# A change to a kernel

A Trainium2 kernel in raw Bass. Each change is traced through the code before it is run; then its result is given, and at the end why.

## The inputs

From the reference program:

~~~python
D_MODEL = 2048
BATCH = 1
SEQ = 256
DEPTH = 2
MIX_WIDTH = D_MODEL
MLSTM_WIDTH = MIX_WIDTH // 2
MLSTM_HEADS = 4
MLSTM_DV = MLSTM_WIDTH // MLSTM_HEADS
MLSTM_DK = MLSTM_DV // 2
MLSTM_CHUNK = 64
POOL_WIDTH = MIX_WIDTH - MLSTM_WIDTH
POOL_WINDOWS = (2, 4, 8, 16)
POOL_GROUP = POOL_WIDTH // len(POOL_WINDOWS)
EVEN_SIZES = (MLSTM_HEADS * MLSTM_DK, MLSTM_HEADS * MLSTM_DK, MLSTM_WIDTH, MLSTM_WIDTH, MLSTM_HEADS, MLSTM_HEADS, POOL_WIDTH)
EVEN_IN = sum(EVEN_SIZES)
GLA_HEADS = 4
GLA_DK_TOTAL = D_MODEL // 2
GLA_DV_TOTAL = D_MODEL
GLA_DK = GLA_DK_TOTAL // GLA_HEADS
GLA_DV = GLA_DV_TOTAL // GLA_HEADS
GLA_GATE_RANK = 16
GLA_TAU = 16.0
GLA_CHUNK = 32
ODD_SIZES = (GLA_DK_TOTAL, GLA_DK_TOTAL, GLA_DV_TOTAL, GLA_DV_TOTAL, GLA_GATE_RANK)
ODD_IN = sum(ODD_SIZES)
PEER_KEYS = 128
PEER_EXPERTS = PEER_KEYS * PEER_KEYS
PEER_HEADS = 8
PEER_QDIM = 256
PEER_HALF = PEER_QDIM // 2
PEER_TOPK = 16
PEER_BLOCK = 128
N_EVEN = (DEPTH + 1) // 2
N_ODD = DEPTH // 2
def setup_inputs(seed: int = 0) -> dict:
    key = jax.random.key(seed)
    ks = jax.random.split(key, 21)
    f32 = jnp.float32
    def nrm(k, shape, std):
        return jax.random.normal(k, shape, f32) * std
    def gain(k, shape):
        return 1.0 + 0.02 * jax.random.normal(k, shape, f32)
    return {
        'x': jax.random.normal(ks[0], (BATCH, SEQ, D_MODEL), f32),
        'e_norm': gain(ks[1], (N_EVEN, D_MODEL)),
        'e_w_in': nrm(ks[2], (N_EVEN, D_MODEL, EVEN_IN), D_MODEL ** -0.5),
        'e_b_igate': nrm(ks[3], (N_EVEN, MLSTM_HEADS), 0.1),
        'e_b_fgate': 3.0 + nrm(ks[4], (N_EVEN, MLSTM_HEADS), 0.5),
        'e_head_gain': gain(ks[5], (N_EVEN, MLSTM_WIDTH)),
        'e_w_pool': nrm(ks[6], (N_EVEN, len(POOL_WINDOWS), POOL_GROUP, POOL_GROUP), POOL_GROUP ** -0.5),
        'e_pool_scale': gain(ks[7], (N_EVEN, POOL_WIDTH)),
        'e_w_out': nrm(ks[8], (N_EVEN, MIX_WIDTH, D_MODEL), MIX_WIDTH ** -0.5),
        'o_norm': gain(ks[9], (N_ODD, D_MODEL)),
        'o_w_in': nrm(ks[10], (N_ODD, D_MODEL, ODD_IN), D_MODEL ** -0.5),
        'o_w_gate': nrm(ks[11], (N_ODD, GLA_GATE_RANK, GLA_DK_TOTAL), GLA_GATE_RANK ** -0.5),
        'o_b_gate': nrm(ks[12], (N_ODD, GLA_DK_TOTAL), 0.1),
        'o_head_gain': gain(ks[13], (N_ODD, GLA_DV_TOTAL)),
        'o_w_out': nrm(ks[14], (N_ODD, GLA_DV_TOTAL, D_MODEL), GLA_DV_TOTAL ** -0.5),
        'f_norm': gain(ks[15], (DEPTH, D_MODEL)),
        'f_w_q': nrm(ks[16], (DEPTH, D_MODEL, PEER_HEADS * PEER_QDIM), D_MODEL ** -0.5),
        'f_sub_keys': nrm(ks[17], (DEPTH, PEER_HEADS, 2, PEER_KEYS, PEER_HALF), PEER_HALF ** -0.5),
        'f_u': nrm(ks[18], (DEPTH, PEER_EXPERTS, D_MODEL), D_MODEL ** -0.5),
        'f_v': nrm(ks[19], (DEPTH, PEER_EXPERTS, D_MODEL), PEER_HEADS ** -0.5),
        'final_norm': gain(ks[20], (D_MODEL,)),
    }
def setup_inputs(seed=0):
    import zlib
    import numpy as np
    out = dict(_drawn_inputs(seed))
    spreads = {}
    factors = {'e_b_igate': 200.0, 'o_head_gain': 28.488, 'final_norm': 23.652}
    for name, (base, spread) in spreads.items():
        noise = np.random.default_rng([zlib.crc32(name.encode()), seed]).standard_normal(out[name].shape)
        drawn = base * np.exp(spread * noise) if base else spread * noise
        out[name] = jnp.asarray(drawn.astype(out[name].dtype))
    for name, factor in factors.items():
        out[name] = (out[name] * factor).astype(out[name].dtype)
    return out
~~~

## The kernel

This version passes the check below. Parts that the changes do not touch are left out, as marked.

~~~python
from contextlib import ExitStack
import concourse.bass as bass
import numpy as np
from concourse import mybir
F32 = mybir.dt.float32
F32R = mybir.dt.float32r
BF16 = mybir.dt.bfloat16
U32 = mybir.dt.uint32
ALU = mybir.AluOpType
ACT = mybir.ActivationFunctionType
AX = mybir.AxisListType
P = 128
D = 2048
T = 256
TB = T // P
KB = D // P
# ... lines 17 to 25 left out
N_KEYS = 128
# ... lines 27 to 29 left out
U_TURNS = N_KEYS // 4
# ... lines 31 to 38 left out
BACK_PIECE = KB * T // BACK
GAIN_PIECES = 8
GAIN_FROM = 5
V_TURN = 8
# ... lines 43 to 47 left out
SLAB = 1024
RING = 4
# ... lines 50 to 79 left out
def decoder_kernel(nc, x_in, dense0, dense1, u0, u1, v_tab, keys, gains, last_gain, gates_in, w_pool, inv_count,
                   w_glow, w_gate, out):
    ctx = ExitStack()
    with ctx:
        def sb(name, shape, dt=F32):
            return ctx.enter_context(nc.sbuf_tensor(name, shape, dt))
        def S(name):
            return ctx.enter_context(nc.semaphore(name))
# ... lines 88 to 90 left out
        act_hi_t = sb("act_hi_t", [P, KB, T], F32R)
        act_lo_t = sb("act_lo_t", [P, KB, T], F32R)
        ring_base = nc.sbuf_base
        w_raw = sb("w_raw", [P, RING, SLAB])
        w_lo = nc.alloc_sbuf_tensor_at("w_lo", [P, RING, SLAB], F32R, offset=ring_base)
        w_hi = sb("w_hi", [P, RING, SLAB], F32R)
# ... lines 97 to 117 left out
        ps = ctx.enter_context(nc.psum_tensor("ps", [P, 8, 512], F32))
# ... lines 119 to 126 left out
        s_hi = S("s_hi")
        s_lo = S("s_lo")
        s_used = S("s_used")
# ... lines 130 to 139 left out
        s_ahi = S("s_ahi")
        s_alo = S("s_alo")
# ... lines 142 to 197 left out
        s_u_ps = S("s_u_ps")
# ... lines 199 to 201 left out
        s_mix = S("s_mix")
        s_chi = S("s_chi")
        s_clo = S("s_clo")
# ... lines 205 to 210 left out
        V_BANKS = ((2, 7), (0, 1))
# ... lines 212 to 226 left out
        def bank(b, n=512, k=None):
            a = ps[:, b, 0:n]
            return a if k is None else a.rearrange("p (k t) -> p k t", k=k)
# ... lines 230 to 242 left out
        OUT_BANKS = {0: ((2, 7), (0, 3)), 1: ((2, 7), (0, 1))}
# ... lines 244 to 256 left out
        def gb_piece(c, b, k):
            n = P * T
            q, half = k // 2, k % 2
# ... lines 260 to 272 left out
        def lin(turn, m, a):
            return turn * m + a if isinstance(turn, int) else turn[0] * (3 * m) + (turn[1] * m + a)
# ... lines 275 to 278 left out
        def u_bank(turn, tb):
            return 4 + (2 * fixed(turn) + tb) % 3
        UPRIGHT = 7
        FILL = {("h", 0): 0, ("y", 0): 1, ("k", 0): 2, ("h", 1): 3, ("y", 1): 4, ("k", 1): 5}
        block = ctx.enter_context(nc.Block())
        @block.sync
        def _(sp):
# ... lines 286 to 288 left out
            def load(slot, n, src, wait=True):
                if wait:
                    sp.wait_ge(s_used, n - (RING - 1))
                sp.dma_start(w_raw[:, slot, :], src).then_inc(s_landed[slot], 16)
            for layer, (dense, u) in enumerate(((dense0, u0), (dense1, u1))):
                n0 = SLAB0["qk", layer]
                def fill(c):
# ... lines 296 to 317 left out
                def shuffle(j, b, k):
                    if k == 0:
                        sp.wait_ge(s_mix, j * 2 + (2 * U_TURNS * layer + 2))
# ... lines 321 to 370 left out
        def _(pool):
# ... lines 372 to 409 left out
            def whole(fill):
                for c in range(CHUNKS):
                    pool.wait_ge(s_alo, KB * fill + 2 * c + 2)
                    pool.tensor_tensor(at(HT + 512 * c, 512, 2), act_hi_t[:, 2 * c:2 * c + 2, :].bitcast(F32),
                                       act_lo_t[:, 2 * c:2 * c + 2, :].bitcast(F32), ALU.add).then_inc(s_h, 1)
            def tiles(o, j0, shift=0):
                return at(o, 8 * E_PW, 8)[:, j0:8, E_PAD - shift:E_PAD - shift + T]
            pool.wait_ge(s_used, 1)
# ... lines 418 to 421 left out
            pool.wait_ge(s_used, 8)
            pool.dma_start(at(E_WPOOL, 2048), w_pool).then_inc(s_consts, 16)
            pool.wait_ge(s_used, 12)
            pool.dma_start(at(E_ICNT, 1024), inv_count).then_inc(s_consts, 16)
            pool.wait_ge(s_used, 16)
# ... lines 427 to 468 left out
            for layer in range(2):
# ... lines 470 to 475 left out
                for c in range(PIECES):
                    pool.wait_ge(s_used, SLAB0["wq", layer] + 3 * c + 1)
                    pool.dma_start(spill[:, PIECE * c:PIECE * (c + 1)], at(XT + PIECE * c, PIECE)).then_inc(s_spill, 16)
                pool.wait_ge(s_spill, 16 * PIECES * (layer + 1))
                pool.wait_ge(s_filled, 16 * U_TURNS * (layer + 1))
# ... lines 481 to 497 left out
                def weights(c, k):
                    pool.wait_ge(s_used, vbase + 8 * (c - 2) + k)
                    if k == 0:
                        pool.wait_ge(s_weighted, U_TURNS * layer + c - 1)
                    dst, src = gb_piece(c, c % 2, k)
                    pool.dma_start(dst, src).then_inc(s_gb[c % 2], 16)
                def back(c):
                    piece = slice(BACK_PIECE * c, BACK_PIECE * (c + 1))
                    pool.wait_ge(s_used, vbase + 2 * KB + RING + 12 * c)
                    pool.dma_start(at(XT + BACK_PIECE * c, BACK_PIECE), spill[:, piece]).then_inc(s_reload, 16)
                def norm_weights(g):
                    w = D // GAIN_PIECES
                    pool.wait_ge(s_used, vbase + 2 * KB + RING + 12 * (g + GAIN_FROM) + 6)
# ... lines 511 to 520 left out
                if layer == 0:
                    pool.wait_ge(s_weighted, U_TURNS)
                    pool.memset(gb[:, 0, :], 0.0).then_inc(s_zero, 1)
                if layer == 0:
                    pool.wait_ge(s_used, SLAB0["qk", 1])
# ... lines 526 to 529 left out
        def _(act):
# ... lines 531 to 536 left out
            def hi(slot, n):
                act.wait_ge(s_landed[slot], (n // RING + 1) * 16 if isinstance(n, int) else (n - slot) * 4 + 16)
                act.activation(w_hi[:, slot, :], w_raw[:, slot, :], ACT.Copy).then_inc(s_hi, 1)
# ... lines 540 to 573 left out
            def block_to(name, layer, o, func=ACT.Copy, width=T, skip=0, scale=1.0, hi_part=None):
                n0 = SLAB0[name, layer]
                turnwise = [0]
                def evac(b):
# ... lines 578 to 584 left out
                    act.wait_ge(s_used, b * 2 + (n0 + 2))
                    act.activation(dst, bank(par, T), func, scale=scale).then_inc(s_evac, 1)
                return evac
            def v_groups(layer, ngroups, o, row):
                n0 = SLAB0["v", layer]
                for g in range(ngroups):
# ... lines 591 to 598 left out
                    def evac(g=g):
                        act.wait_ge(s_used, n0 + 8 * g + 8)
# ... lines 601 to 626 left out
            def turned_hi(k, js=range(KB)):
                for j in js:
                    if j % 4 == 0:
                        act.wait_ge(s_turned, TB * KB * k + KB + j + 4)
                    act.activation(act_hi_t[:, j, :].rearrange("p (b t) -> p b t", b=TB), turned(j), ACT.Copy,
                                   scale=gain[:, G_NORM[k] + j:G_NORM[k] + j + 1]).then_inc(s_ahi, 1)
# ... lines 633 to 652 left out
            def chunk_hi(c):
                act.activation(act_hi_t[:, 2 * c:2 * c + 2, :], at(HT + 512 * c, 512, 2), ACT.Copy).then_inc(s_ahi, 2)
            def even():
# ... lines 656 to 711 left out
                act.wait_ge(s_used, SLAB0["out", 0] - 1)
# ... lines 713 to 721 left out
            def odd():
                deviations(2, 4)
                norm(2, SLAB0["qk", 1])
                def gl_copy():
                    act.wait_ge(s_gl_ps, 1)
                    act.activation(big[0:G_RANK, O_GLT:O_GLT + T], ps[0:G_RANK, 7, 0:T], ACT.Copy).then_inc(s_gl, 1)
# ... lines 728 to 766 left out
                def v_evac(g):
                    act.wait_ge(s_used, SLAB0["v", 1] + 8 * g + 8)
# ... lines 769 to 776 left out
                for g in range(G_HEADS):
                    for q in range(8):
                        if g == G_HEADS - 1 and q == 5:
                            act.wait_ge(s_used, SLAB0["out", 1] - 2)
# ... lines 781 to 804 left out
            def experts(layer):
# ... lines 806 to 809 left out
                def q_evac(b):
# ... lines 811 to 815 left out
                    act.wait_ge(s_used, b * 2 + (qbase + 2))
                    if not (isinstance(b, int) and b < 2 and layer == 0):
                        act.wait_ge(s_sc_ps, b + 16 * layer)
                    act.activation(at(K_QS + T * par, T), bank(par, T), ACT.Copy).then_inc(s_evac, 1)
                s_turn = [0]
                def sc_save(q):
                    if isinstance(q, int):
# ... lines 823 to 826 left out
                        act.activation(sc[:, :, head, par, :], bank(2 + par, T, TB), ACT.Copy).then_inc(s_sc, 1)
                    else:
# ... lines 829 to 833 left out
                        act.activation(dst, bank(2 + par, T, TB), ACT.Copy).then_inc(s_sc, 1)
# ... lines 835 to 837 left out
                def gelu(i, tb, shuffled=False):
                    if tb == 0:
                        act.wait_ge(s_u_ps, lin(i, 1, U_TURNS * layer + 1))
                    else:
                        act.wait_ge(s_used, lin(i, 8, ubase + 8))
# ... lines 843 to 845 left out
                    elif not (isinstance(m, int) and m == 0):
                        act.wait_ge(s_mix, m)
# ... lines 848 to 851 left out
                    else:
                        act.activation(stage[:, :], bank(u_bank(i, tb)), ACT.Gelu).then_inc(s_gelu, 1)
# ... lines 854 to 872 left out
                def c_hi(i, q, buf):
                    act.activation(act_hi_t[:, buf, :].rearrange("p (b a f) -> p b a f", b=TB, a=QUADS),
                                   expert_block(i, q), ACT.Copy).then_inc(s_chi, 1)
                last = U_TURNS - 1
                hi(0, vbase)
                act.wait_ge(s_weighted, U_TURNS * layer + 1)
                act.wait_ge(s_used, vbase - 7)
# ... lines 880 to 886 left out
                def v_blocks(i, blocks):
                    for q in blocks:
                        hi(2 * q % 4, i * 2 * V_TURN + (vbase + 2 * q))
                        if q % 4 == 0:
                            act.wait_ge(s_weighted, i * 2 + (U_TURNS * layer + q // 4 + 1))
                        c_hi(i, q, q)
                        hi(2 * q % 4 + 1, i * 2 * V_TURN + (vbase + 2 * q + 1))
                v_blocks(0, range(2, V_TURN))
                root_table()
                act.wait_ge(s_mix, 2 * U_TURNS * (layer + 1))
# ... lines 897 to 900 left out
                for s in range(8):
                    hi(s % 4, vbase + 2 * N_KEYS - 8 + s)
                    if s == 0:
                        act.wait_ge(s_weighted, U_TURNS * (layer + 1))
# ... lines 905 to 920 left out
        def _(dve):
# ... lines 922 to 926 left out
            def lo(slot, n):
                dve.wait_ge(s_hi, n + 1)
                dve.tensor_tensor(w_lo[:, slot, :], w_raw[:, slot, :], w_hi[:, slot, :].bitcast(F32),
                                  ALU.subtract).then_inc(s_lo, 1)
# ... lines 931 to 944 left out
            def residual(layer, first=RING):
                n0 = SLAB0["out", layer]
                for s in range(first, 32):
                    lo(s % RING, n0 + s)
                    if s % 8 == 3:
                        g = s // 8 - 1
                        dve.wait_ge(s_used, n0 + 8 * g + 8)
# ... lines 952 to 955 left out
                for tb in range(TB):
                    if tb == 0:
                        dve.wait_ge(s_ypart, 4 * layer + 1)
                    else:
                        dve.wait_ge(s_used, n0 + 32)
                    dve.tensor_tensor(xs(tb, 3), xs(tb, 3), bank(OUT_BANKS[layer][1][tb]), ALU.add).then_inc(s_xadd, 1)
# ... lines 962 to 972 left out
            def turned_lo(k, fill, js=range(KB)):
                for j in js:
                    if j % 4 == 0:
                        dve.wait_ge(s_ahi, KB * fill + j + 4)
                    dve.scalar_tensor_tensor(out=act_lo_t[:, j, :].rearrange("p (b t) -> p b t", b=TB), in0=turned(j),
                                             scalar=gain[:, G_NORM[k] + j:G_NORM[k] + j + 1],
                                             in1=act_hi_t[:, j, :].bitcast(F32).rearrange("p (b t) -> p b t", b=TB),
                                             op0=ALU.mult, op1=ALU.subtract).then_inc(s_alo, 1)
# ... lines 981 to 984 left out
            def chunk_lo(fill, c):
                dve.wait_ge(s_ahi, KB * fill + 2 * c + 2)
                dve.tensor_tensor(act_lo_t[:, 2 * c:2 * c + 2, :], at(HT + 512 * c, 512, 2),
                                  act_hi_t[:, 2 * c:2 * c + 2, :].bitcast(F32), ALU.subtract).then_inc(s_alo, 2)
# ... lines 989 to 1090 left out
            def odd():
# ... lines 1092 to 1104 left out
                def cleared():
                    dve.wait_ge(s_ahi, KB * (FILL["h", 1] + 1))
# ... lines 1107 to 1248 left out
            def experts(layer):
                norm(2 * layer + 1, FILL["k", layer], SLAB0["wq", layer])
                ubase = SLAB0["u", layer]
                def mix(tb):
                    dve.wait_ge(s_upright, TB * layer + tb + 1)
                    dve.tensor_copy(whole_turn(U_TURNS - 1)[:, :, tb],
                                    bank(UPRIGHT).rearrange("p (q a f) -> p q a f", q=4, a=QUADS)).then_inc(s_mix, 1)
                def weigh(c, b):
                    if isinstance(c, int) and c == U_TURNS - 1:
                        dve.wait_ge(s_mix, 2 * U_TURNS * (layer + 1))
# ... lines 1259 to 1262 left out
                    else:
                        dve.wait_ge(s_gb[b], c * (8 * GB_PIECES) + (16 * (U_TURNS // 2 - 1) * layer - 8 * b) * GB_PIECES)
                    rows = big[:, c * CHUNK:(c + 1) * CHUNK] if isinstance(c, int) else big[:, bass.ds(c * CHUNK, CHUNK)]
# ... lines 1266 to 1268 left out
                def turn_quads(i, tb, b):
                    dve.wait_ge(s_gelu, i * 2 + (2 * U_TURNS * layer + tb + 1))
                    if tb == 0 and isinstance(i, int) and i == SHUFFLED - 1:
                        for half in range(TB):
                            dve.wait_ge(s_scattered[half], 16 * TOPK * HEADS * (layer + 1))
                    elif tb == 0 and not (isinstance(i, int) and i < 2 and layer == 0):
                        dve.wait_ge(s_shuffled[b], i * 128 + (256 * SHUFFLES[b] * layer - 128 * b))
                    dve.transpose(quads_of(i, b)[:, tb, :], stage[:, :]).then_inc(s_mix, 1)
                def topk_turn(item, n0, slabs, counts, turn=None, beside=None):
# ... lines 1278 to 1280 left out
                    for s, some in zip(slabs, counts):
                        lo(s % 4, n0 + s)
                        if turn is not None and s in (2, 6):
# ... lines 1284 to 1288 left out
                    assert next(steps, None) is None
# ... lines 1290 to 1313 left out
                for n, first in enumerate((10, 17, 24)):
                    dve.wait_ge(s_sc, 16 * layer + 2 * (n // TB) + 3)
                    topk_turn(n, qbase, range(first, first + 7), EARLY_STEPS)
# ... lines 1317 to 1338 left out
                m0 = N_KEYS * layer
                def quads(x):
                    return x.rearrange("p (b a f) -> p b a f", b=TB, a=QUADS)
                def c_lo(i, q, buf):
                    dve.wait_ge(s_chi, i * V_TURN + (m0 + q + 1))
                    dve.tensor_tensor(quads(act_lo_t[:, buf, :]), expert_block(i, q),
                                      quads(act_hi_t[:, buf, :].bitcast(F32)), ALU.subtract).then_inc(s_clo, 1)
# ... lines 1346 to 1353 left out
                def v_blocks(i, blocks):
                    for q in blocks:
                        lo(2 * q % 4, i * 2 * V_TURN + (vbase + 2 * q))
                        c_lo(i, q, q)
                        lo(2 * q % 4 + 1, i * 2 * V_TURN + (vbase + 2 * q + 1))
                        if q % 4 == 2:
                            weigh(i * 2 + (q // 4 + 1), 1 - q // 4)
                v_blocks(0, range(2, V_TURN))
                with dve.Fori(1, N_KEYS // V_TURN - 1) as i:
                    v_blocks(i, range(V_TURN))
                v_blocks(N_KEYS // V_TURN - 1, range(V_TURN - 4))
                k = 2 * layer + 2
                def add(n):
                    tb, c = BY_BANK[n]
                    if c < 2:
                        dve.wait_ge(s_used, vbase + 2 * N_KEYS - RING)
                    elif n < 7:
                        dve.wait_ge(s_ypart, 4 * layer + 1 + (n - 4) + 1)
                    else:
                        dve.wait_ge(s_used, vbase + 2 * N_KEYS)
                    dve.tensor_tensor(xs(tb, c), xs(tb, c), bank(2 * c + tb),
# ... lines 1375 to 1378 left out
                for s in range(8):
                    lo(s % 4, vbase + 2 * N_KEYS - 8 + s)
                    if s < 4:
                        c_lo(N_KEYS // V_TURN - 1, V_TURN - 4 + s, V_TURN - 4 + s)
# ... lines 1383 to 1408 left out
                    finished(0, 3)
                deviation(k, 1)
                if layer == 1:
                    dve.wait_ge(s_diag, TB * k + 2)
                    finished(1, 2)
                    finished(1, 3)
            even()
            experts(0)
            odd()
# ... lines 1418 to 1436 stand in the diff
                def blk(i, par, first=False):
                    if first and strict:
                        pe.wait_ge(s_evac, b0)
                    elif not (isinstance(i, int) and b0 + 2 * i + par < 2):
                        pe.wait_ge(s_evac, i * 2 + (b0 + par - 1))
                    for half in range(2):
                        s = 2 * par + half
                        half_block(s, i * 4 + (n0 + s), par, half, fill if first and par == 0 else None)
                blk(0, 0, True)
# ... lines 1446 to 1451 left out
                        between(i * 2 - 1, 1)
                    blk(i, 1)
                    if between:
                        between(i * 2, 0)
                if between:
                    between(nblocks - 1)
            def v_groups(layer, ngroups):
                n0 = SLAB0["v", layer]
                for g in range(ngroups):
# ... lines 1461 to 1478 stand in the diff
                    for j in range(KB):
                        pe.matmul(ps[:, j // 4 * 2 + tb, P * (j % 4):P * (j % 4 + 1)],
# ... lines 1481 to 1513 stand in the diff
                gemm("qk", 0, 8, fill=FILL["h", 0])
                pe.wait_ge(s_pool, POOL_CONSTS)
                pe.wait_ge(s_consts, 16 * N_CONSTS)
                wg = at(E_WG, 16 * WG_W, 16)
                pe.wait_ge(s_h, CHUNKS)
                for j in range(KB):
                    ins = pe.matmul(ps[0:WG_W, 7, 0:T], wg[:, j, :], at(HT + T * j, T), start=j == 0, stop=j == KB - 1)
                ins.then_inc(s_gates_ps, 1)
                v_groups(0, 2)
                sel = big[0:4, E_SEL:E_SEL + 1024].rearrange("p (h t) -> p h t", h=4)
                rows = lambda r: big[0:4, E_ROWS + T * r:E_ROWS + T * (r + 1)]
                def scores(h):
# ... lines 1526 to 1531 left out
                    for o, s, t0 in ((0, 0, 0), (T, P, P)):
                        out = ps[:, 3 + h % 2, o:o + T - t0]
# ... lines 1534 to 1538 left out
                    for o, s, t0 in ((0, 0, 0), (T, P, P)):
                        ins = pe.matmul(ps[:, 5 + h % 2, o:o + T - t0], at(E_K + T * h + s, P),
                                        at(E_Q + T * h + t0, T - t0), start=True, stop=True)
                    ins.then_inc(s_s_ps, 1)
                def outputs(h):
# ... lines 1544 to 1549 left out
                    for vt in range(2):
                        v = [at(E_V + 1024 * sb_ + 256 * h + P * vt, P) for sb_ in range(2)]
                        pe.matmul(ps[:, 7, T * vt:T * vt + T], v[0], w[:, 0:T], start=True, stop=True)
                        pe.matmul(ps[:, 7, T * vt + P:T * vt + T], v[1], w[:, T:384], start=False, stop=False,
                                  skip_group_check=True)
                    pe.matmul(ps[:, 2, 0:T], at(ONES[0], P), w[:, 0:T], start=True, stop=True)
                    pe.matmul(ps[:, 2, P:T], at(ONES[0], P), w[:, T:384], start=False, stop=False, skip_group_check=True)
                    pe.matmul(ps[:, 2, T:2 * T], sel[:, h, 0:P], rows(5), start=True, stop=True).then_inc(s_num_ps, 1)
# ... lines 1558 to 1565 left out
                def square_sums():
                    pe.wait_ge(s_dm, M_HEADS)
                    for h in range(M_HEADS):
                        pe.wait_ge(s_hsq, h + 1)
                        for vt in range(2):
                            ins = pe.matmul(ps[:, 3 + h // 2, T * (h % 2):T * (h % 2) + T], at(ONES[0], P),
# ... lines 1572 to 1574 left out
                def blocks(name, beside):
                    b0, n0 = BLOCK0[name, 0], SLAB0[name, 0]
                    for b in range(8):
                        pe.wait_ge(s_evac, b0 + b - 1)
                        for half in range(2):
                            half_block((2 * b + half) % 4, n0 + 2 * b + half, b % 2, half)
# ... lines 1581 to 1588 left out
            def odd():
                def low():
                    pe.wait_ge(s_consts, 16 * (N_CONSTS + 2))
                    pe.wait_ge(s_h, 2 * CHUNKS)
                    for j in range(KB):
                        ins = pe.matmul(ps[0:G_RANK, 7, 0:T], at(O_WGL + G_RANK * j, G_RANK), at(HT + T * j, T),
                                        start=j == 0, stop=j == KB - 1)
                    ins.then_inc(s_gl_ps, 1)
                def gate(r):
# ... lines 1598 to 1600 left out
                    for j in range(4 * r, 4 * r + 4):
                        b = 7 if j % 4 < 2 else 2
                        ins = pe.matmul(ps[:, b, T * (j % 2):T * (j % 2) + T],
# ... lines 1604 to 1606 left out
                def group(g):
# ... lines 1608 to 1611 left out
                    for j in range(8):
                        c = T * (j // 2 % 2) + G_SUB * g
                        ins = pe.matmul(ps[0:n, 3 + 2 * sb_ + j // 4, c:c + G_SUB], ke[:, j, 0:n],
                                        qe[:, j, G_SUB * g:G_SUB * (g + 1)], start=j % 2 == 0, stop=j % 2 == 1)
                    ins.then_inc(s_att_ps, 1)
                def cross():
                    pe.wait_ge(s_ke, exp_count(CROSS + 1))
                    for j in range(8):
                        c = T * (j // 2 % 2) + P
                        ins = pe.matmul(ps[:, 3 + j // 4, c:c + P], at(O_KX, 1024, 8)[:, j, :],
# ... lines 1622 to 1625 left out
                for b in range(KB):
                    pe.wait_ge(s_evac, BLOCK0["qk", 1] + b - 1)
                    for half in range(2):
                        half_block((2 * b + half) % 4, q0 + 2 * b + half, b % 2, half, FILL["h", 1] if b == 0 else None)
# ... lines 1630 to 1632 left out
                for b in range(KB):
                    pe.wait_ge(s_evac, BLOCK0["r", 1] + b - 1)
                    for half in range(2):
                        half_block((2 * b + half) % 4, r0 + 2 * b + half, b % 2, half)
# ... lines 1637 to 1641 left out
                def o_head(h):
# ... lines 1643 to 1646 left out
                    for vt in range(4):
# ... lines 1648 to 1650 left out
                        pe.matmul(ps[:, b, o:o + T], v[0], w[0], start=True, stop=True)
                        ins = pe.matmul(ps[:, b, o + P:o + T], v[1], w[1][:, P:T], start=False, stop=False,
                                        skip_group_check=True)
                    ins.then_inc(s_o_ps, 1)
                def o_ssq(h):
                    pe.wait_ge(s_oadd, h + 1)
                    if h == 0:
                        pe.wait_ge(s_tri, 1)
                    if h >= 2:
                        pe.wait_ge(s_hstd, 2 + h - 1)
                    pe.matmul(o_sum(h), at(ONES[1], P), at(O_KE + 1024 * h, T), start=True, stop=True).then_inc(s_ssq_ps, 1)
                v0 = SLAB0["v", 1]
                for g in range(G_HEADS):
                    if g == 1:
                        pe.wait_ge(s_evac, BLOCK0["out", 1])
# ... lines 1666 to 1683 stand in the diff
                            o_ssq(g - 1)
                out_gemm(1, {0: lambda: o_head(G_HEADS - 1), 2: lambda: o_ssq(G_HEADS - 1)})
            def experts(layer):
                pe.wait_ge(s_keys, 16 * (layer + 1))
                def key_scores(q, par=None):
                    par = q % 2 if par is None else par
                    pe.wait_ge(s_evac, q + (BLOCK0["wq", layer] + 1))
                    if not (isinstance(q, int) and q < 2):
                        pe.wait_ge(s_sc, q + 16 * layer)
                    rhs = at(K_KEYS + P * q, P) if isinstance(q, int) else big[:, bass.ds(q * P + K_KEYS, P)]
                    for tb in range(TB):
                        ins = pe.matmul(ps[:, 2 + par, P * tb:P * (tb + 1)], at(K_QS + T * par + P * tb, P), rhs,
                                        start=True, stop=True)
                    ins.then_inc(s_sc_ps, 1)
# ... lines 1698 to 1717 stand in the diff
                    pe.wait_ge(s_gelu, lin(i, 2, 2 * U_TURNS * layer + tb + 1))
                    if not (isinstance(m, int) and m == 0):
                        pe.wait_ge(s_mix, m)
                    for q in range(4):
                        ins = pe.transpose(ps[:, UPRIGHT, P * q:P * (q + 1)], stage[:, P * q:P * (q + 1)], ident[:, :])
                    ins.then_inc(s_upright, 1)
                def u_turn(i):
                    for s in range(8):
                        u_slab(i, s)
                u_turn(0)
                u_turn(1)
                with pe.Fori(0, (U_TURNS - 2) // 3) as j:
# ... lines 1730 to 1769 stand in the diff
                        ins = v_piece(s, 1, V_TURN - 4 + s % 4, tb, n)
                        if s == 7:
                            ins.then_inc(s_ypart, 1)
                for s in range(8 - HELD, 8):
                    v_piece(s, 1, V_TURN - 4 + s % 4, 1, 1).then_inc(s_used, 1)
                if layer == 0:
                    turn(2)
            even()
            experts(0)
# ... lines 1779 to 1782 left out
def lay_out(x, e_norm, e_w_in, e_b_igate, e_b_fgate, e_head_gain, e_w_pool, e_pool_scale, e_w_out,
# ... lines 1784 to 1791 left out
    def table(u):
        return u.reshape(U_TURNS, 512, 8, 2, P).transpose(0, 2, 4, 3, 1).reshape(2 * N_KEYS, P, SLAB)
# ... lines 1794 to 1831 left out
~~~

## The check

Each version is built for the chip and then run in the instruction-level simulator with its race detector on. The run must end, and the outputs must be finite and agree with the reference within bounds. A version can fail by a data race, a semaphore race, a deadlock, NaN or inf, wrong values, a read of memory that it has not written, or a refusal by the build. The simulator fills memory that was never written with NaN and refuses most reads of bytes that still belong to an earlier tile. The race detector takes semaphore waits and drains, with what follows from them, as order. Queue order serves between TensorE's matmuls and transposes, except in the row-tile case below; on another engine it does not order a compute instruction's write after an earlier compute instruction's read, whatever the distance. It also counts as data races, when nothing orders them, two engines on one PSUM bank and 32-partition quadrant, reads included; two matmuls from different row tiles of one tiling mode into one bank and quadrant; and two Pool instructions in which different Q7 cores both read or both write the same 16 partitions, the cores being counted from each operand's start partition. A wait on an engine's compute instruction covers its earlier compute instructions. Most reads of SBUF or PSUM bytes last written under another tensor's name are refused, padding included.

## Change 1, to the kernel above

~~~diff
--- before.py
+++ after.py
@@ -1418,19 +1418,44 @@
             experts(1)
         @block.tensor
         def _(pe):
-            def three(out, wh, wl, xh, xl, start=False, stop=False, **kw):
-                pe.matmul(out, wh, xl, start=start, stop=False, **kw)
-                pe.matmul(out, wl, xh, start=False, stop=False, **kw)
-                return pe.matmul(out, wh, xh, start=False, stop=stop, **kw)
             def half_block(slot, n, b, half, fill=None):
+                out = ps[:, b, 0:T]
+                def part(k):
+                    return 8 * half + k, slice(P * k, P * (k + 1))
+                pe.wait_ge(s_hi, n + 1)
+                if fill is not None and half == 0:
+                    pe.wait_ge(s_alo, KB * fill + 4)
+                for k in range(8):
+                    kb, c = part(k)
+                    if fill is not None:
+                        pe.wait_ge(s_ahi, KB * fill + max(kb, 3) + 1)
+                    pe.matmul(out, w_hi[:, slot, c], act_hi_t[:, kb, :], start=kb == 0, stop=False)
+                for k in range(8):
+                    kb, c = part(k)
+                    if fill is not None:
+                        pe.wait_ge(s_alo, KB * fill + max(kb, 3) + 1)
+                    pe.matmul(out, w_hi[:, slot, c], act_lo_t[:, kb, :], start=False, stop=False)
                 pe.wait_ge(s_lo, n + 1)
                 for k in range(8):
-                    kb = 8 * half + k
-                    if fill is not None:
-                        pe.wait_ge(s_alo, KB * fill + max(kb, 3) + 1)
-                    c = slice(P * k, P * (k + 1))
-                    ins = three(ps[:, b, 0:T], w_hi[:, slot, c], w_lo[:, slot, c], act_hi_t[:, kb, :],
-                                act_lo_t[:, kb, :], start=kb == 0, stop=kb == KB - 1)
+                    kb, c = part(k)
+                    ins = pe.matmul(out, w_lo[:, slot, c], act_hi_t[:, kb, :], start=False, stop=kb == KB - 1)
+                ins.then_inc(s_used, 1)
+            def rows_slab(n, q, out_of):
+                t = [slice(P * tb, P * (tb + 1)) for tb in range(TB)]
+                c = [slice(512 * k, 512 * (k + 1)) for k in range(2)]
+                pe.wait_ge(s_hi, n + 1)
+                for act in (act_hi_t, act_lo_t):
+                    for k in range(2):
+                        kb = 2 * q + k
+                        for tb in range(TB):
+                            pe.matmul(out_of(tb), act[:, kb, t[tb]], w_hi[:, q % 4, c[k]],
+                                      start=kb == 0 and act is act_hi_t, stop=False)
+                pe.wait_ge(s_lo, n + 1)
+                for k in range(2):
+                    kb = 2 * q + k
+                    for tb in range(TB):
+                        ins = pe.matmul(out_of(tb), act_hi_t[:, kb, t[tb]], w_lo[:, q % 4, c[k]], start=False,
+                                        stop=kb == KB - 1)
                 ins.then_inc(s_used, 1)
             def gemm(name, layer, nblocks, fill=None, between=None, strict=False):
                 n0, b0 = SLAB0[name, layer], BLOCK0[name, layer]
@@ -1461,18 +1486,7 @@
                     if g >= 2:
                         pe.wait_ge(s_vevac, 4 * layer + 2 * (g - 1))
                     for q in range(8):
-                        pe.wait_ge(s_lo, n0 + 8 * g + q + 1)
-                        for k in range(2):
-                            kb = 2 * q + k
-                            c = slice(512 * k, 512 * (k + 1))
-                            for tb in range(TB):
-                                t = slice(P * tb, P * (tb + 1))
-                                out = ps[:, 3 + 2 * (g % 2) + tb, :]
-                                pe.matmul(out, act_lo_t[:, kb, t], w_hi[:, q % 4, c], start=kb == 0, stop=False)
-                                pe.matmul(out, act_hi_t[:, kb, t], w_lo[:, q % 4, c], start=False, stop=False)
-                                ins = pe.matmul(out, act_hi_t[:, kb, t], w_hi[:, q % 4, c], start=False,
-                                                stop=kb == KB - 1)
-                        ins.then_inc(s_used, 1)
+                        rows_slab(n0 + 8 * g + q, q, lambda tb: ps[:, 3 + 2 * (g % 2) + tb, :])
             def turn(k):
                 for tb in range(TB):
                     pe.wait_ge(s_diag, TB * k + tb + 1)
@@ -1481,33 +1495,35 @@
                                   at(XT + D * tb + P * j, P), diag[:, tb, :], start=True, stop=True).then_inc(s_turned, 1)
             def out_gemm(layer, beside):
                 n0 = SLAB0["out", layer]
-                def piece(g, q, tb):
-                    for k in range(2):
-                        kb = 2 * q + k
-                        if g == 0 and tb == 0:
-                            pe.wait_ge(s_alo, KB * FILL["y", layer] + kb + 1)
-                        c = slice(512 * k, 512 * (k + 1))
-                        t = slice(P * tb, P * (tb + 1))
-                        o = bank(OUT_BANKS[layer][g % 2][tb])
-                        pe.matmul(o, act_lo_t[:, kb, t], w_hi[:, q % 4, c], start=kb == 0, stop=False)
-                        pe.matmul(o, act_hi_t[:, kb, t], w_lo[:, q % 4, c], start=False, stop=False)
-                        ins = pe.matmul(o, act_hi_t[:, kb, t], w_hi[:, q % 4, c], start=False, stop=kb == KB - 1)
+                def terms(g, q, tb, parts):
+                    for act, w in parts:
+                        for k in range(2):
+                            kb = 2 * q + k
+                            if g == 0 and tb == 0 and w is w_hi:
+                                pe.wait_ge(s_ahi if act is act_hi_t else s_alo, KB * FILL["y", layer] + kb + 1)
+                            ins = pe.matmul(bank(OUT_BANKS[layer][g % 2][tb]), act[:, kb, P * tb:P * (tb + 1)],
+                                            w[:, q % 4, 512 * k:512 * (k + 1)], start=kb == 0 and act is act_hi_t and w is w_hi,
+                                            stop=kb == KB - 1 and w is w_lo)
                     return ins
+                by_hi, by_lo = ((act_hi_t, w_hi), (act_lo_t, w_hi)), ((act_hi_t, w_lo),)
                 for g in range(4):
                     if g >= 2:
                         pe.wait_ge(s_xadd, rows_added(2 * layer + 1, 2 * (g - 1)))
                     for q in range(8 if g < 3 else 8 - HELD):
+                        pe.wait_ge(s_hi, n0 + 8 * g + q + 1)
+                        terms(g, q, 0, by_hi)
+                        terms(g, q, 1, by_hi)
                         pe.wait_ge(s_lo, n0 + 8 * g + q + 1)
-                        piece(g, q, 0)
-                        piece(g, q, 1).then_inc(s_used, 1)
+                        terms(g, q, 0, by_lo)
+                        terms(g, q, 1, by_lo).then_inc(s_used, 1)
                         if g == 0 and q in beside:
                             beside[q]()
                 for q in range(8 - HELD, 8):
                     pe.wait_ge(s_lo, n0 + 24 + q + 1)
-                    ins = piece(3, q, 0)
+                    ins = terms(3, q, 0, by_hi + by_lo)
                 ins.then_inc(s_ypart, 1)
                 for q in range(8 - HELD, 8):
-                    piece(3, q, 1).then_inc(s_used, 1)
+                    terms(3, q, 1, by_hi + by_lo).then_inc(s_used, 1)
                 turn(2 * layer + 1)
             def even():
                 turn(0)
@@ -1666,18 +1682,7 @@
                     if g >= 2:
                         pe.wait_ge(s_vevac, 4 + 2 * (g - 1))
                     for q in range(8):
-                        pe.wait_ge(s_lo, v0 + 8 * g + q + 1)
-                        for k in range(2):
-                            kb = 2 * q + k
-                            c = slice(512 * k, 512 * (k + 1))
-                            for tb in range(TB):
-                                t = slice(P * tb, P * (tb + 1))
-                                out = bank(V_BANKS[g % 2][tb])
-                                pe.matmul(out, act_lo_t[:, kb, t], w_hi[:, q % 4, c], start=kb == 0, stop=False)
-                                pe.matmul(out, act_hi_t[:, kb, t], w_lo[:, q % 4, c], start=False, stop=False)
-                                ins = pe.matmul(out, act_hi_t[:, kb, t], w_hi[:, q % 4, c], start=False,
-                                                stop=kb == KB - 1)
-                        ins.then_inc(s_used, 1)
+                        rows_slab(v0 + 8 * g + q, q, lambda tb: bank(V_BANKS[g % 2][tb]))
                         if g and q == 1:
                             o_head(g - 1)
                         if g and q == 3:
@@ -1698,20 +1703,34 @@
                 gemm("wq", layer, 16, fill=FILL["k", layer], between=key_scores, strict=True)
                 u0_ = SLAB0["u", layer]
                 def u_slab(i, s):
-                    pe.wait_ge(s_lo, lin(i, 8, u0_ + s + 1))
-                    for tb in range(TB):
-                        t, o = slice(P * tb, P * (tb + 1)), bank(u_bank(i, tb))
-                        if s == 0:
+                    n = lin(i, 8, u0_ + s + 1)
+                    def products(tb, act, w):
+                        for k in range(2):
+                            kb = 2 * s + k
+                            ins = pe.matmul(bank(u_bank(i, tb)), act[:, kb, P * tb:P * (tb + 1)],
+                                            w[:, s % 4, 512 * k:512 * (k + 1)], start=kb == 0 and act is act_hi_t and w is w_hi,
+                                            stop=kb == KB - 1 and w is w_lo)
+                        return ins
+                    pe.wait_ge(s_hi, n)
+                    if s in (0, 7):
+                        for tb in range(TB):
                             m = lin(i, 2, 2 * U_TURNS * layer + tb - 2)
-                            if not (isinstance(m, int) and m <= 0):
+                            if s == 0 and not (isinstance(m, int) and m <= 0):
                                 pe.wait_ge(s_gelu, m)
-                        for k in range(2):
-                            kb, c = 2 * s + k, slice(512 * k, 512 * (k + 1))
-                            pe.matmul(o, act_lo_t[:, kb, t], w_hi[:, s % 4, c], start=kb == 0, stop=False)
-                            pe.matmul(o, act_hi_t[:, kb, t], w_lo[:, s % 4, c], start=False, stop=False)
-                            ins = pe.matmul(o, act_hi_t[:, kb, t], w_hi[:, s % 4, c], start=False, stop=kb == KB - 1)
-                        if s == 7 and tb == 0:
-                            ins.then_inc(s_u_ps, 1)
+                            products(tb, act_hi_t, w_hi)
+                            products(tb, act_lo_t, w_hi)
+                            if tb == 0:
+                                pe.wait_ge(s_lo, n)
+                            ins = products(tb, act_hi_t, w_lo)
+                            if s == 7 and tb == 0:
+                                ins.then_inc(s_u_ps, 1)
+                    else:
+                        for act in (act_hi_t, act_lo_t):
+                            for tb in range(TB):
+                                products(tb, act, w_hi)
+                        pe.wait_ge(s_lo, n)
+                        for tb in range(TB):
+                            ins = products(tb, act_hi_t, w_lo)
                     ins.then_inc(s_used, 1)
                 def upright(i, tb):
                     m = lin(i, 2, 2 * U_TURNS * layer + tb)
@@ -1730,40 +1749,52 @@
                     for c in range(2, 5):
                         u_turn((j, c))
                 v0, m0 = SLAB0["vt", layer], N_KEYS * layer
+                def v_term(act, w, s, half, buf, tb, n, start=False):
+                    return pe.matmul(bank(4 * half + 2 * n + tb), act[:, buf, P * tb:P * (tb + 1)],
+                                     w[:, s % 4, 512 * n:512 * (n + 1)], start=start, stop=False, skip_group_check=True)
                 def v_piece(s, half, buf, tb, n, first=False):
-                    t, c = slice(P * tb, P * (tb + 1)), slice(512 * n, 512 * (n + 1))
-                    o = bank(4 * half + 2 * n + tb)
-                    pe.matmul(o, act_lo_t[:, buf, t], w_hi[:, s % 4, c], start=first, stop=False, skip_group_check=True)
-                    pe.matmul(o, act_hi_t[:, buf, t], w_lo[:, s % 4, c], start=False, stop=False, skip_group_check=True)
-                    return pe.matmul(o, act_hi_t[:, buf, t], w_hi[:, s % 4, c], start=False, stop=False,
-                                     skip_group_check=True)
+                    v_term(act_hi_t, w_hi, s, half, buf, tb, n, first)
+                    v_term(act_lo_t, w_hi, s, half, buf, tb, n)
+                    return v_term(act_hi_t, w_lo, s, half, buf, tb, n)
+                PIECES_OF = [(tb, n) for tb in range(TB) for n in range(2)]
+                def v_slab(s, half, buf, slab, block=None):
+                    if block is not None:
+                        pe.wait_ge(s_chi, block)
+                    pe.wait_ge(s_hi, slab)
+                    for tb, n in PIECES_OF:
+                        v_term(act_hi_t, w_hi, s, half, buf, tb, n)
+                    if block is not None:
+                        pe.wait_ge(s_clo, block)
+                    for tb, n in PIECES_OF:
+                        v_term(act_lo_t, w_hi, s, half, buf, tb, n)
+                    pe.wait_ge(s_lo, slab)
+                    for tb, n in PIECES_OF:
+                        ins = v_term(act_hi_t, w_lo, s, half, buf, tb, n)
+                    ins.then_inc(s_used, 1)
+                def v_first():
+                    pe.wait_ge(s_clo, m0 + 1)
+                    for half in range(2):
+                        upright(U_TURNS - 1, half)
+                        pe.wait_ge(s_lo, v0 + half + 1)
+                        for tb, n in PIECES_OF:
+                            if half and tb == 1 and n == 1:
+                                pe.wait_ge(s_mix, 2 * U_TURNS * (layer + 1))
+                            ins = v_piece(half, half, 0, tb, n, True)
+                        ins.then_inc(s_used, 1)
                 def v_blocks(i, blocks):
                     for q in blocks:
-                        first = isinstance(i, int) and i == 0 and q == 0
-                        pe.wait_ge(s_clo, i * V_TURN + (m0 + q + 1))
                         for half in range(2):
                             s = 2 * q + half
-                            if first:
-                                upright(U_TURNS - 1, half)
-                            pe.wait_ge(s_lo, i * 2 * V_TURN + (v0 + s + 1))
-                            for tb in range(TB):
-                                for n in range(2):
-                                    if first and half and tb == 1 and n == 1:
-                                        pe.wait_ge(s_mix, 2 * U_TURNS * (layer + 1))
-                                    ins = v_piece(s, half, q, tb, n, first)
-                            ins.then_inc(s_used, 1)
-                v_blocks(0, range(V_TURN))
+                            v_slab(s, half, q, i * 2 * V_TURN + (v0 + s + 1),
+                                   i * V_TURN + (m0 + q + 1) if half == 0 else None)
+                v_first()
+                v_blocks(0, range(1, V_TURN))
                 with pe.Fori(1, N_KEYS // V_TURN - 1) as i:
                     v_blocks(i, range(V_TURN))
                 v_blocks(N_KEYS // V_TURN - 1, range(V_TURN - 4))
                 for s in range(8 - HELD):
-                    if s < 4:
-                        pe.wait_ge(s_clo, m0 + N_KEYS - 4 + s + 1)
-                    pe.wait_ge(s_lo, v0 + 2 * N_KEYS - 8 + s + 1)
-                    for tb in range(TB):
-                        for n in range(2):
-                            ins = v_piece(s, s // 4, V_TURN - 4 + s % 4, tb, n)
-                    ins.then_inc(s_used, 1)
+                    v_slab(s, s // 4, V_TURN - 4 + s % 4, v0 + 2 * N_KEYS - 8 + s + 1,
+                           m0 + N_KEYS - 4 + s + 1 if s < 4 else None)
                 for s in range(8 - HELD, 8):
                     pe.wait_ge(s_lo, v0 + 2 * N_KEYS - 8 + s + 1)
                     for tb, n in ((0, 0), (0, 1), (1, 0)):
~~~

### Trace

1. Hunks in order.
- `half_block`: `three` is removed. There are now three loops over k: w_hi·act_hi after `s_hi`/`s_ahi`, w_hi·act_lo after `s_alo`, w_lo·act_hi after `s_lo`. Bank b.
- `rows_slab` is new: the same split for two row tiles. It is used by `v_groups` (banks 3 to 6) and by layer 1's v loop (`V_BANKS`).
- `out_gemm`: `piece` becomes `terms` with part lists `by_hi`, `by_lo`. Banks `OUT_BANKS`.
- `u_slab`: `products`, with slabs 0 and 7 kept tile by tile. Banks 4 to 6.
- Expert v part: `v_term`, `v_piece`, `v_slab`, `v_first`. Banks 0 to 7, semaphores `s_chi`, `s_clo`, `s_hi`, `s_lo`.

2. Do the ring slots hold the right data when PE reads after `s_hi` alone? `w_lo` sits at `ring_base`, on top of `w_raw`, while `w_hi` has its own bytes. `hi` writes `w_hi[:, slot, :]` and increments `s_hi`. Slab n makes the count n+1, and PE waits n+1. `lo` overwrites the raw bytes after `s_hi` n+1, and PE touches `w_lo` only after `s_lo` n+1. Both early products read `w_hi` only.

3. Can slot reuse now overtake a reader? The DMA of slab n waits `s_used >= n-3`, so slab n-4 must be finished. In every new helper `s_used` is on the last matmul, which follows the `s_lo` wait. The chain DVE `lo(n-4)` read of `w_hi`, `s_lo`, PE, `s_used`, DMA, `s_landed`, ACT `hi(n)` therefore stays whole. Matmuls complete in program order as the TensorE page states, so one increment covers the earlier reads.

4. `half_block` start and accumulation. Block 0, half 0: kb=0 w_hi·act_hi has `start=True`; the other 23 matmuls have False. In half 1, kb=15 of the w_lo loop has stop. Across 48 matmuls each product appears once: hi·hi, hi·lo, lo·hi. `start` comes first in the bank, so nothing is lost when it clears the bits.

5. Turned data in bank 0. `turned(j)` lives in bank `j // 4 * 2 + tb`, so j=0..3 fill banks 0 and 1. ACT reads them for `act_hi_t` and DVE for `act_lo_t`. If PE wrote bank 0 after `s_ahi` only, DVE could still be reading it. The added `pe.wait_ge(s_alo, KB * fill + 4)` stands before the first matmul and covers both banks, since `turned_lo` itself waits for the ACT copies. Later j sit in banks 2 to 7, where this block does not write. Half 1 ends with `s_alo` at 16*fill+16, so banks 2 to 7 are free for key scores, gates and v.

6. Bank reuse between blocks: `s_evac` at `i * 2 + (b0 + par - 1)` is explicit and ahead of the call. In `blocks` and `odd` it is the same kind of wait. It does not lean on `s_lo`.

7. `rows_slab`, layer 0. g=0 goes to banks 3, 4 and g=1 to 5, 6. Their former contents, the turned data, were released in step 5. Slab q=0: kb=0, act_hi, tb 0 and 1 each start in their own bank, then kb=1, then act_lo, then w_lo. Only kb=0 with act_hi starts. q=7 stops at kb=15 in w_lo. The slot `q % 4` equals n%4 if n0 is a multiple of 4, as before.

8. `rows_slab`, layer 1. g=0 uses (2,7), g=1 uses (0,1), and g=1 has `s_evac` ahead. g=2 and 3 wait `s_vevac` 6 and 8, the evacuation of groups 0 and 1. Banks 2 and 7 held `gate` results before g=0. Their readers are in left-out lines; `cross` waits on `s_ke`, which comes from the gates, but its place relative to v is not printed. Nothing printed shows DVE reading them late.

9. `out_gemm`, g=0. Is the high part in order when `s_ahi` is at KB*FILL+kb+1? `chunk_hi(c)` increments by 2 after writing kb 2c, 2c+1, and `chunk_lo` waits `KB * fill + 2 * c + 2`, so that count stands for chunks in order. At FILL 1, kb=0 waits 17 and 18 arrives. The act_lo term waits `s_alo` 17 likewise. tb=1 and `by_lo` follow on the same queue.

10. Bank 2 at out g=0, now reached before `s_lo`. Layer 0: `outputs` put sums in bank 2, and the `square_sums` waits on `s_dm` and all `s_hsq` lie between. Layer 1: v group 2 used (2,7). Its evacuation `v_evac` is printed on ACT with `s_used` v0+24, and ACT's `hi` of the first out slab is in the same stream; the exact order of those lines is left out. The y copies on ACT come after `act.wait_ge(s_used, SLAB0["out", 1] - 2)`, further along than that evacuation's wait. g=1 banks (0,3) or (0,1): all 16 `s_alo` have been waited on, and `o_head(3)`, which consumes v group 3, runs at q=0. g>=2 waits `s_xadd` explicitly.

11. Early writes of y into `act_hi_t`: ACT waits `out-1` in layer 0 and `out-2` in layer 1. The slabs still running read kb 8..15 (half 1) or kb 12..15 (q=6,7). The new loops keep those ranges: `part(k)` gives 8..15, `rows_slab` gives 2q+k.

12. Held pieces: `by_hi + by_lo` after `s_lo`; the last returned matmul is w_lo, k=1. DVE reads bank 0 after `s_ypart` while PE writes the tb=1 bank, a different one.

13. `u_slab`. Turn 0 uses banks 4,5, turn 1 uses 6,4, turn 2 uses 5,6. Turn 1, tb=1 has m=1 and waits `s_gelu` 1, the release of bank 4. Turn 2, tb=0 waits 2, the release of bank 5. The wait precedes the `start` matmul because slab 0 stays tile by tile. In slab 7 tb=0 finishes with `s_u_ps` before tb=1, and gelu of tb=0 reads another bank than the one then written. Middle slabs write both banks before slab 7 signals anything. `n` already holds the +1.

14. `v_first` keeps the old order: clo m0+1, upright, lo, four pieces, with `s_mix` before bank 7 (half 1, tb 1, n 1). Starts come once in each of 8 banks. `v_blocks(0, range(1, 8))` goes on with q=1: chi m0+2, slabs v0+3 and v0+4. Trip i=1, q=0: chi/clo m0+9, slab v0+17. Last 8 slabs: s=3 waits m0+128, slab v0+252; s=4 has buffer 4 again, already waited for.

15. Can `c_hi` overwrite a buffer DVE `c_lo` or PE still reads? `c_hi(i, q)` follows `hi` of slab 16i+2q, whose load needed `s_used` at 16i+2q-3 past vbase, beyond the buffer's previous slabs 16i+2q-16 and -15. PE had waited for `s_clo` before counting those, so DVE's read is covered too.

16. Deadlock: every new wait (`s_hi`, `s_ahi`, `s_chi`) is a prerequisite of one that was already demanded before the same `s_used`, so no cycle is added. In the printed lines each such semaphore is raised by ACT alone and only grows.

17. The last reads: `add` reads banks 0..3 after slab s=3, and `v_slab` with s>=4 writes 4..7. Operands are F32R in SBUF with PSUM output, widths 256 or 512, one bank. Whether `three` is called in a left-out line cannot be seen; no printed line calls it.

18. Weighing: no fault was found. The riskiest new access is the first matmul into bank 0 while DVE may still read the turned data; `pe.wait_ge(s_alo, KB * fill + 4)` closes it. The remaining doubt is a left-out PSUM reader on DVE formerly covered by `s_lo`. The forecast is a pass.

Verdict before the run: it passes the check (chance of passing: 86 in 100).

### Result

The version passed the check. It also gave the right result on a Trainium2 chip.

## Why change 1 passed

A near version failed with a data race:

~~~text
PsumBankConflict: PSUM bank conflict (core 0): PE WRITE(ps) and the earlier DVE READ(ps) both use PSUM bank 0, partitions 0-31, and nothing orders them: the earlier instruction is DVE instruction #11 and engine PE is only synchronized with DVE instructions through #6.
[cut]
~~~

From that version to this one:

~~~diff
--- before.py
+++ after.py
@@ -1424,4 +1424,6 @@
                     return 8 * half + k, slice(P * k, P * (k + 1))
                 pe.wait_ge(s_hi, n + 1)
+                if fill is not None and half == 0:
+                    pe.wait_ge(s_alo, KB * fill + 4)
                 for k in range(8):
                     kb, c = part(k)
~~~

The easiest place to break was the first matmul of `half_block` into bank 0. `turned(j)` for j = 0 to 3 lies in banks 0 and 1. ACT reads it into `act_hi_t`, and DVE reads it again in `turned_lo`. The kernel before the change waited `s_alo` at `KB * fill + max(kb, 3) + 1`, which is `KB * fill + 4` for kb = 0, before any matmul, so DVE's four reads were over.

The new order puts w_hi·act_hi first. For its own operands that product needs only `s_hi` and `s_ahi`, and those order ACT's work, not DVE's read of PSUM.

The near version lacks exactly the two lines ending in `pe.wait_ge(s_alo, KB * fill + 4)`. Its message names a PE write and an earlier DVE read in bank 0, with PE synchronized with DVE only through #6 while the read is #11. Instruction #11 is likely one of the `turned_lo` reads; the message does not name its line.

The rule is in the PSUM skill page and the stated check: two engines on one bank and quadrant must be ordered, whatever the address. The later banks 2 to 7 are released by the `s_alo` waits in the act_lo loop, which reach `KB * fill + 16` in half 1. The other reordered products kept their slots and banks; the `start` flag moved from act_lo·w_hi to act_hi·w_hi, which is now the first product into each bank.

The trace in hindsight. The forecast was right. Step 5 decided it: it found that `s_ahi` alone would leave DVE's read of bank 0 open and that the `s_alo` wait at `KB * fill + 4` in the code closes it. Steps 8 and 10 rested partly on left-out readers of banks 2 and 7. Step 9 took `chunk_hi` and `chunk_lo` as the writers of the y fill, though those calls are not printed. Step 17 could not see whether `three` is still called somewhere. The pass settles these doubts for the check, and the right result on the chip agrees for that run.

To carry over. When matmuls are reordered so that a product needing fewer operands goes first, check whether the wait moved behind it was also releasing the output's PSUM bank from another engine's read.
